# A change to a kernel

A Trainium2 kernel in raw Bass. Each change is traced through the code before it is run; then its result is given, and at the end why.

## The inputs

From the reference program:

~~~python
D_MODEL = 1024
BATCH = 1
SEQ = 256
DEPTH = 2
N_MIXERS = 3
BLOCK = 128
NORM_EPS = 1e-6
SB_HEADS = 16
SB_HEAD_DIM = 64
SB_WIDTH = SB_HEADS * SB_HEAD_DIM
MLA_HEADS = 8
MLA_NOPE_DIM = 128
MLA_ROPE_DIM = 64
MLA_QK_DIM = MLA_NOPE_DIM + MLA_ROPE_DIM
MLA_V_DIM = 128
MLA_Q_RANK = 256
MLA_KV_RANK = 128
MLA_WIDTH = MLA_HEADS * MLA_V_DIM
ROPE_THETA = 10000.0
SWA_HEADS = 16
SWA_KV_HEADS = 4
SWA_GROUP = SWA_HEADS // SWA_KV_HEADS
SWA_HEAD_DIM = 64
SWA_WINDOW = 128
SWA_WIDTH = SWA_HEADS * SWA_HEAD_DIM
DEPTH_2 = 1
GRID_W = 64
CTX_LEN = 256
N_MOD = 6
EPS = 1e-6
NEG_INF = -1e30
D_MIX = D_MODEL
NA_HEAD_DIM = 64
D_NA = D_MIX // 2
NA_HEADS = D_NA // NA_HEAD_DIM
NA_WIN_H = 8
NA_WIN_W = 16
RPB_H = 2 * NA_WIN_H - 1
RPB_W = 2 * NA_WIN_W - 1
D_HY = D_MIX // 4
HY_ORDER = 2
HY_SHORT = 3
HY_EMB = 33
HY_FILT = 64
HY_FAST_DECAY = 0.3
HY_SLOW_DECAY = 1.5
HY_TARGET = 1e-2
D_CF = D_MIX - D_NA - D_HY
CF_KERNEL = 31
D_IN = 3 * D_NA + (HY_ORDER + 1) * D_HY + 2 * D_CF
def setup_inputs(seed=0):
    out = dict(first_inputs(seed))
    for name, value in second_inputs(seed + 1).items():
        if name != "x":
            out[name + "_2"] = value
    return out
def setup_inputs(seed=0):
    import zlib
    import numpy as np
    out = dict(_drawn_inputs(seed))
    spreads = {}
    factors = {'l0_norm': 4.179,
     'l1_norm': 8.0,
     'l1_q_a_norm': 8.0,
     'l1_kv_a_norm': 8.0,
     'l1_q_head_norm': 8.0,
     'l1_k_head_norm': 8.0,
     'ctx_2': 2.844,
     'b_mod_2': 4.706,
     'norm1_g_2': 8.0,
     'norm2_g_2': 28.059,
     'na_rpb_2': 64.0,
     'hy_short_b_2': 21.529,
     'hy_filt_b1_2': 8.0,
     'hy_filt_freq_2': 8.0,
     'hy_filt_b2_2': 8.0,
     'cf_dw_b_2': 64.0,
     'cf_ln_g_2': 200.0,
     'cf_ln_b_2': 200.0,
     'final_norm_g_2': 25.26,
     'cf_dw_w_2': 3.109}
    for name, (base, spread) in spreads.items():
        noise = np.random.default_rng([zlib.crc32(name.encode()), seed]).standard_normal(out[name].shape)
        drawn = base * np.exp(spread * noise) if base else spread * noise
        out[name] = jnp.asarray(drawn.astype(out[name].dtype))
    for name, factor in factors.items():
        out[name] = (out[name] * factor).astype(out[name].dtype)
    return out
~~~

## The kernel

This version passes the check below. Parts that the changes do not touch are left out, as marked.

~~~python
import math
from collections import deque
from contextlib import ExitStack
import numpy as np
# ... lines 5 to 10 stand in the diff
T = 256
D = 1024
NEG = -1e30
NSLOT = 6
SLOT = 4096
TWO_PI = 2.0 * math.pi
MAGIC = 1.5 * 2.0 ** 23
COLS = {}
def _cols_layout():
    at = 0
# ... lines 21 to 27 left out
CONST = {}
def _const_layout():
    at = 0
# ... lines 31 to 36 left out
NCONST = _const_layout()
# ... lines 38 to 44 left out
    def activation(self, *a, **k):
        return lambda e: e.activation(*a, **k)
    def tensor_scalar(self, *a, **k):
        return lambda e: e.tensor_scalar(*a, **k)
    def tensor_tensor(self, *a, **k):
        return lambda e: e.tensor_tensor(*a, **k)
    def scalar_tensor_tensor(self, *a, **k):
        return lambda e: e.scalar_tensor_tensor(*a, **k)
    def tensor_copy(self, *a, **k):
        return lambda e: e.tensor_copy(*a, **k)
# ... lines 55 to 73 left out
class Queue:
    def __init__(self, name, sem):
        self.name, self.sem, self.n, self.items, self.seen = name, sem, 0, [], {}
    def waits(self, after):
        need = {}
        for tok in after:
            if tok is None:
                continue
            s, v = tok
            if self.seen.get(id(s), 0) < v:
                need[id(s)] = (s, max(v, need.get(id(s), (s, 0))[1]))
        for k, (s, v) in need.items():
            self.seen[k] = v
            self.items.append(("w", s, v))
    def __call__(self, fn, *after):
        self.waits(after)
        self.n += 1
        self.items.append(("i", fn(REC), self.sem, 1))
        return (self.sem, self.n)
    def dma(self, fn, sem, *after):
        self.waits(after)
        self.items.append(("i", fn(REC), sem, 16))
    def more(self, fn):
        self.items.append(("m", fn(REC)))
class Buf:
    def __init__(self, ap):
        self.ap, self.free = ap, ()
def build_program(nc, ins, outs, level=99):
# ... lines 102 to 109 stand in the diff
    act = Queue("act", sem("s_act"))
    dve = Queue("dve", sem("s_dve"))
# ... lines 112 to 126 stand in the diff
    BB = late[1][:, 10 * T:18 * T]
    R = late[2][:, NCONST:NCONST + 11 * T]
    at = CONST["fwd"][0]
    ring += [late[1][:, 0:SLOT], late[2][:, at:at + SLOT], late[0][:, 0:SLOT]]
    b16 = ctx.enter_context(nc.sbuf_tensor("b16", [128, 256], mybir.dt.bfloat16))
# ... lines 132 to 137 left out
    banks = [Buf(ctx.enter_context(nc.psum_tensor(f"ps{i}", [128, 512], F32))) for i in range(8)]
    turn = [0]
    rota = [5]
    def bank():
        b = banks[turn[0] % rota[0]]
        turn[0] += 1
        return b
    def c_(name, a=None, b=None):
        at, n = CONST[name]
        return CC[:, at + (a or 0):at + (n if b is None else b)]
    def p_(name, i=0, n=1):
        at, _ = COLS[name]
        return PC[:, at + i:at + i + n]
    def v3(t, c, w=T, at=0):
        return t[:, at:at + c * w].rearrange("p (c t) -> p c t", c=c)
    s_ld = {}
    def load(q, name, dst, src, *after):
        s = sem("s_ld_" + name)
# ... lines 156 to 162 left out
    def mark(name):
        MARKS.append((name, CNT[0], CNT[1]))
    slot_sem = [sem(f"s_ring{i}") for i in range(NSLOT + 3)]
    slot_uses = [0] * (NSLOT + 3)
    slot_free = [()] * (NSLOT + 3)
# ... lines 168 to 180 stand in the diff
    def rsq(ap, *k):
        act.items.append(("t", "sqrt_and_others"))
# ... lines 183 to 195 stand in the diff
        k1 = dve(lambda e: e.tensor_scalar(sm_r, b.ap[:, 0:T], -1.0 / dim, eps, ALU.mult, ALU.add), k, *smr_free[0])
        b.free = (k1,)
        k2 = rsq(sm_r, k1)
        ko = []
        for c in range(nch):
# ... lines 201 to 205 left out
        smr_free[0] = (k3,) if bias_of is None else (ko[-1], (dve.sem, dve.n))
# ... lines 207 to 210 left out
    def proj_T(W, kW, hsrc, kh, cols, nch, consume):
        for j0 in range(0, len(cols), 2):
            b = bank()
            js = cols[j0:j0 + 2]
            for n, j in enumerate(js):
                for c in range(nch):
                    first = n == 0 and c == 0
                    if c < nch - 1:
                        pe.waits([kW, kh[c]] + (list(b.free) if first else []))
                        pe.more(lambda e, n=n, j=j, c=c: mm(
                            e, b.ap[:, n * T:(n + 1) * T], W[:, c, j:j + 128], hsrc(c), c == 0, False))
                    else:
                        k = pe(lambda e, n=n, j=j, c=c: mm(
                            e, b.ap[:, n * T:(n + 1) * T], W[:, c, j:j + 128], hsrc(c), c == 0, True), kW, kh[c],
                            *(b.free if first else ()))
            b.free = consume(j0, b, k)
        return k
    def proj_tok(W, kW, hsrc, kh, t, a, n, nch, consume, order=None):
        b = bank()
        for c in range(nch):
            f = lambda e, c=c: mm(e, b.ap[:, 0:n], hsrc(c)[:, t * 128:(t + 1) * 128], W[:, c, a:a + n], c == 0, c == nch - 1)
            if c < nch - 1:
                pe.waits([kW, kh[c]] + (list(b.free) if c == 0 else []))
                pe.more(f)
            else:
                k = pe(f, kW, kh[c], *(b.free if c == 0 else ()))
        b.free = consume(b, k)
        return k
    fillers = []
    def fill(n=1):
# ... lines 241 to 260 stand in the diff
                    c = half * 4 + j0 + n
                    xc = xT[:, c * T:(c + 1) * T]
                    if scale_of is None:
                        kk = dve(lambda e, n=n, xc=xc: e.tensor_tensor(xc, b.ap[:, n * T:(n + 1) * T], xc, ALU.add), k, *k_extra)
                    else:
                        kk = dve(lambda e, n=n, xc=xc, c=c: e.scalar_tensor_tensor(
# ... lines 267 to 285 stand in the diff
    s2 = sil3[:, :, 0:2]
    cview = PC[:, COLS["c"][0]:COLS["c"][0] + 16].rearrange("p (c t) -> p c t", c=8)
    k_c0 = dve(lambda e: e.memset(sil[:, :], 0.0))
    k_c = act(lambda e: e.activation(s2, cview, ACT.Tanh, scale=0.5), k_pc, k_c0)
    k_c = dve(lambda e: e.scalar_tensor_tensor(s2, s2, 1.0, cview, ALU.add, ALU.mult), k_c)
# ... lines 291 to 293 left out
    def mod_piece(g, i):
        b = banks[5]
        def run():
            W, kW, slot = piece(I["w_mod_2"][0].rearrange("(c p) n -> p c n", p=128)[:, 2 * i:2 * i + 2, g * 2048:(g + 1) * 2048], 2, 2048)
            pe.waits([k_c, kW, *b.free])
# ... lines 299 to 307 left out
            if i == 3:
                k1 = act(lambda e: e.activation(mtmp.ap, b.ap[:, :], ACT.Copy), k, *mtmp.free, *k_spec)
# ... lines 310 to 312 left out
                src = b.ap[:, :].rearrange("p (j q r) -> p q j r", j=4, q=4)[:, :, :, 0:2]
                dst = mod[:, 32 * g:32 * g + 32].rearrange("p (q j r) -> p q j r", q=4, j=4)
# ... lines 315 to 323 left out
    def m_(group, c, ctx_=0):
        j = (group * 8 + c) * 2 + ctx_
        return mod[:, j:j + 1]
    def hyena_filters():
# ... lines 328 to 338 left out
        kk = BB[0:64, 1280:1536]
# ... lines 340 to 365 left out
        ks = []
        for t in range(2):
            bf, bb = bank(), bank()
            k1 = pe(lambda e: mm(e, bf.ap[:, :], h[:, t * 128:(t + 1) * 128], w3[:, 0:512], True), k, kw3, *bf.free)
# ... lines 370 to 375 left out
            k4 = dve(lambda e: e.tensor_tensor(o2(tmp), o2(bb.ap[:, :]), dcb, ALU.mult), k2, *(ks[-1:]))
            bf.free, bb.free = (k3,), (k4,)
            k5 = dve(lambda e: e.tensor_tensor(diff[:, t, :], summ[:, t, :], tmp, ALU.subtract), k3, k4)
            k6 = dve(lambda e: e.tensor_tensor(summ[:, t, :], summ[:, t, :], tmp, ALU.add), k5)
# ... lines 380 to 383 left out
        KA, KB, KC = v3(SPEC, 2, 512), v3(SPEC, 2, 512, at=1024), v3(SPEC, 1, 512, at=2048)
        last = []
        for dst, rhs, lhs in [(KA[:, 0, :], summ, lambda t: fw[:, t, 0:128]), (KA[:, 1, :], summ, lambda t: fw[:, t, 128:256]),
# ... lines 387 to 393 left out
            b.free = (k,)
            last.append(k)
            yield
        kz0 = pool(lambda e: e.memset(KB[0:1, 0, :], 0.0), last[2])
        k_spec.extend([kz0, *last])
# ... lines 399 to 405 stand in the diff
    kq = {}
# ... lines 407 to 447 stand in the diff
        abuf = [Buf(S[:, i * 384:(i + 1) * 384]) for i in range(4)]
        st = {}
        def stage_z(h0):
            bs = {}
            for h in (h0, h0 + 1):
                bs[h] = bank()
                pe.waits([kq[h // 2], kq[8 + h // 2], *bs[h].free])
# ... lines 455 to 460 left out
            for h in bs:
                b = bs[h]
                e_, L = e1[h % 4], Lb[h % 4]
                k0 = dve(lambda e: e.tensor_scalar(L.ap, b.ap[:, 0:384], 0.0, None, ALU.max), k, *L.free)
                k1 = dve(lambda e: e.scalar_tensor_tensor(e_.ap, b.ap[:, 0:384], 0.0, L.ap, ALU.min, ALU.subtract), k0, *e_.free)
                k2 = act(lambda e: e.activation(e_.ap, e_.ap, ACT.Exp), k1)
                k3 = act(lambda e: e.activation(e_.ap, e_.ap, ACT.Ln, bias=1.0), k2)
                k4 = pool(lambda e: e.tensor_tensor(L.ap, L.ap, e_.ap, ALU.add), k3)
                e_.free = (k4,)
                k6 = None
                for a in (0, 256):
                    k6 = pool(lambda e, a=a: e.tensor_tensor(L.ap[:, a:a + 128], L.ap[:, a:a + 128], c_("m01"), ALU.mult), k4, k_cc)
                st[h] = (b, L, k6, k4)
        def stage_c(h):
            b, L, k6, k4 = st[h]
            pe.waits([k6, k4])
# ... lines 477 to 482 left out
            k1 = dve(lambda e: e.tensor_tensor(a.ap, b.ap[:, 0:384], c_("cap"), ALU.min), k, *a.free)
# ... lines 484 to 486 left out
        ku = []
        def stage_o(h0):
            b = banks[6 + (h0 // 2) % 2]
            av = {h: st.pop(h) for h in (h0, h0 + 1)}
            for h in av:
                pe.waits([av[h][1], *b.free, kv[(0, h // 8)], kv[(1, h // 8)]])
            for h in av:
                o = b.ap[64 * (h % 2):64 * (h % 2) + 64, 0:256]
                pe.more(lambda e: mm(e, o, V[:, h * 64:h * 64 + 64], av[h][0].ap[:, 0:256], True, True, True))
            for h in av:
                o = b.ap[64 * (h % 2):64 * (h % 2) + 64, 128:256]
                k = pe(lambda e: mm(e, o, V[:, 1024 + h * 64:1088 + h * 64], av[h][0].ap[:, 256:384], False, True, True))
            for h in av:
                av[h][0].free = (k,)
            c = h0 // 2
            k3 = dve(lambda e: e.scalar_tensor_tensor(U[:, c * T:(c + 1) * T], b.ap[:, 0:256], 0.5,
                                                      G[:, c * T:(c + 1) * T], ALU.mult, ALU.mult), k, kg[c // 2], *k_spec)
            b.free = (k3,)
            ku.append(k3)
        for i in range(8 + 2):
            if i < 8:
# ... lines 508 to 540 stand in the diff
    latT = v3(R, 3, T)
    klt = []
    k_prev = None
    stat_k = []
    for t in range(2):
# ... lines 546 to 549 left out
        kb = dve(lambda e, t=t: e.tensor_scalar(sm[:, 41 + 4 * t:42 + 4 * t], sm[:, 33 + 4 * t:34 + 4 * t], 1.0 / 128, 1e-6, ALU.mult, ALU.add), k)
        k2 = rsq(sm[:, 40 + 4 * t:42 + 4 * t], ka, kb)
        ka = dve(lambda e, t=t: e.tensor_scalar(lat[t][:, 0:256], lat[t][:, 0:256], sm[:, 40 + 4 * t:41 + 4 * t], None, ALU.mult), k2)
        kb = dve(lambda e, t=t: e.tensor_scalar(lat[t][:, 256:384], lat[t][:, 256:384], sm[:, 41 + 4 * t:42 + 4 * t], None, ALU.mult), k2)
# ... lines 554 to 563 stand in the diff
        for j in range(3):
            b, o = (bq, j * T) if j < 2 else (bk, 0)
            k = pe(lambda e, t=t, j=j, b=b, o=o: e.transpose(b.ap[:, o + t * 128:o + t * 128 + 128], lat[t][:, j * 128:(j + 1) * 128], c_("ident")),
                   *stat_k[t], *(b.free if t == 0 else ()))
# ... lines 568 to 571 left out
        klq.append(dve(lambda e, j=j, b=b, o=o, g=g: e.tensor_scalar(latT[:, j, :], b.ap[:, o:o + T], g, None, ALU.mult), k))
    bq.free = bk.free = (klq[-1],)
# ... lines 574 to 587 left out
    for t in range(2):
        x_ = lat[t][:, 384:448]
        o = pe_rope[:, 64 * t:64 * t + 64]
        k = dve(lambda e, x_=x_: e.tensor_tensor(x_, x_, rowg[:, 64:128], ALU.mult), klat[t], k_rowg, stat_k[t][0])
        ka = dve(lambda e, t=t, x_=x_, o=o: e.tensor_tensor(o, x_, cosd(t), ALU.mult), k)
        kb = dve(lambda e, t=t, x_=x_: e.tensor_tensor(t1[:, 0:32], x_[:, 32:64], sind(t)[:, 0:32], ALU.mult), k, *kpe[-1:])
        kc = dve(lambda e, t=t, x_=x_: e.tensor_tensor(t1[:, 32:64], x_[:, 0:32], sind(t)[:, 32:64], ALU.mult), k)
        kpe.append(dve(lambda e, o=o: e.tensor_tensor(o, o, t1, ALU.add), ka, kb, kc))
# ... lines 596 to 602 left out
            def consume(b, k, t=t, g=g):
                o = qt[t][:, g * 384:(g + 1) * 384]
                s = sqb[nsq[0] % 2]
                nsq[0] += 1
                k1 = act(lambda e: e.activation(o, b.ap[:, 0:384], ACT.Copy), k, kpe[0], kpe[1], klq[2])
                k2 = act(lambda e: e.activation(s.ap[:, 0:384], b.ap[:, 0:384], ACT.Square), k, *s.free)
                k3 = dve(lambda e: e.tensor_reduce(ssq[:, t * 8 + 2 * g:t * 8 + 2 * g + 2],
                                                   s.ap[:, 0:384].rearrange("p (h d) -> p h d", h=2), AX.X, ALU.add), k2)
                s.free = (k3,)
                k_qt[(t, g)] = (k1, k3)
                return (k1, k2)
# ... lines 614 to 617 left out
    for t in range(2):
# ... lines 619 to 626 left out
        ka = dve(lambda e, tm2=tm2, tmp=tmp, sb_=sb_: e.tensor_tensor(tm2[:, :, 0:32], tmp[:, :, 32:64], sb_(0, 32), ALU.mult), k, *kqr[-1:])
        kb = dve(lambda e, tm2=tm2, tmp=tmp, sb_=sb_: e.tensor_tensor(tm2[:, :, 32:64], tmp[:, :, 0:32], sb_(32, 64), ALU.mult), k)
        kc = dve(lambda e, tmp=tmp, cb_=cb_: e.tensor_tensor(tmp, tmp, cb_, ALU.mult), ka, kb)
        kqr.append(dve(lambda e, qv=qv, tmp=tmp, tm2=tm2: e.tensor_tensor(qv, tmp, tm2, ALU.add), kc, ka, kb))
    for s in sqb:
        s.free = (kqr[-1],)
# ... lines 633 to 647 left out
        b.free = (k,)
        k_qnT[hp] = k
    qr2 = R[:, 5 * T:5 * T + 512]
    for t in range(2):
# ... lines 652 to 656 left out
        kk = dve(lambda e, b=b, t=t: e.tensor_copy(qrT[:, :, t * 128:(t + 1) * 128], b.ap[:, :].rearrange("p (c t) -> p c t", c=4)), k, (pe.sem, pe.n))
        b.free = (kk,)
# ... lines 659 to 665 left out
    trans_done = (pe.sem, pe.n)
    for t in range(2):
        for g in range(4):
            def consume(b, k, t=t, g=g):
                bb = b.ap[:, :].rearrange("p (h d) -> p h d", h=2)
                o = ktk[t][:, g * 256:(g + 1) * 256].rearrange("p (h d) -> p h d", h=2)
                vv = V[:, t * 1024 + g * 256:t * 1024 + (g + 1) * 256].rearrange("p (h d) -> p h d", h=2)
                s = sqb[nsq[0] % 2]
                nsq[0] += 1
                k1 = act(lambda e: e.activation(o, bb[:, :, 0:128], ACT.Copy), k, trans_done, *kqr)
                k2 = act(lambda e: e.activation(s.ap[:, 0:256].rearrange("p (h d) -> p h d", h=2), bb[:, :, 0:128], ACT.Square), k, *s.free, k_r2)
                k3 = dve(lambda e: e.tensor_reduce(ssk[:, t * 8 + 2 * g:t * 8 + 2 * g + 2],
                                                   s.ap[:, 0:256].rearrange("p (h d) -> p h d", h=2), AX.X, ALU.add), k2)
                k4 = dve(lambda e: e.tensor_copy(vv, bb[:, :, 128:256]), k)
                s.free = (k3,)
                k_kt[(t, g)] = (k1, k3)
                kvv[(t, g)] = k4
                return (k1, k2, k4)
# ... lines 684 to 708 left out
        kk = act(lambda e: e.activation(krT[:, :, t * 128:(t + 1) * 128], b.ap[:, :].rearrange("p (c t) -> p c t", c=4), ACT.Copy), k)
        b.free = (kk,)
# ... lines 711 to 718 left out
        b.free = (k,)
        k_knT[hp] = k
    k_alltr = (pe.sem, pe.n)
    def mla_attention():
        pb = [Buf(S[:, i * 384:(i + 1) * 384]) for i in range(3)]
        pt = [Buf(R[:, 5 * T + i * 384:5 * T + (i + 1) * 384]) for i in range(3)]
        for x_ in pb + pt:
            x_.free = (k_alltr,)
        st = {}
        ku = []
        s8 = lambda h, j: sm[:, 128 + (h % 4) * 8 + j:129 + (h % 4) * 8 + j]
        r0 = [k_b16, klq[2], k_qrT[(0, 0)], k_qrT[(1, 0)], k_knT[("r", 0)], k_knT[("r", 1)]]
        def stage_s(h):
# ... lines 732 to 736 left out
            pe.waits([k_qnT[h // 2], k_knT[h // 2], *r0, *b.free])
# ... lines 738 to 759 left out
        def stage_t(h):
            p, ke = st[h]
            b = bank()
            pe.waits([*ke, *b.free])
# ... lines 764 to 771 left out
        def stage_o(h):
            q, k2 = st.pop(h)
            b = bank()
            pe.waits([k2, *b.free, kvv[(0, h // 2)], kvv[(1, h // 2)]])
            pe.more(lambda e: mm(e, b.ap[:, 0:256], V[:, h * 128:(h + 1) * 128], q.ap[:, 0:256], True, True, True))
            k = pe(lambda e: mm(e, b.ap[:, 128:256], V[:, 1024 + h * 128:1024 + (h + 1) * 128], q.ap[:, 256:384], False, True, True))
            q.free = (k,)
            k3 = dve(lambda e: e.scalar_tensor_tensor(U[:, h * T:(h + 1) * T], b.ap[:, 0:256], 0.5, G[:, h * T:(h + 1) * T], ALU.mult, ALU.mult),
                     k, kg[h // 2], k_alltr)
            b.free = (k3,)
            ku.append(k3)
        for i in range(8 + 3):
# ... lines 784 to 787 left out
            if 0 <= i - 2 < 8:
                stage_t(i - 2)
            if 0 <= i - 3 < 8:
                stage_o(i - 3)
# ... lines 792 to 798 stand in the diff
    k_rw = load(sp, "rw", rw[:, :].rearrange("p (c e) -> p c e", c=8), I["router_w_2"][0].rearrange("(c p) e -> p c e", p=128))
    wmask = A[:, 15 * T:16 * T]
    gs = sm[:, 192:216]
    modv = mod[:, :].rearrange("p (g c t) -> p g c t", g=6, t=2)
# ... lines 803 to 805 left out
    def sc_(c):
        return S[:, c * T:(c + 1) * T]
    state = {}
    def ctx_norm():
        fill(max(0, len(fillers) - 8))
# ... lines 811 to 826 stand in the diff
    CF = A[:, 12 * T:12 * T + 572].rearrange("p (c t) -> p c t", c=2)
    CT = v3(R, 6)
    cy = v3(R, 2, T, at=6 * T)
    kz1 = pool(lambda e: e.memset(HU[:, :, 0:1], 0.0), k_old)
# ... lines 831 to 835 left out
    def consume_mix(ch, b, k):
        bb = b.ap[:, :].rearrange("p (c t) -> p c t", c=2)
        if ch < 6:
            k2 = act(lambda e: e.activation(HU[:, ch:ch + 2, 1:257], bb, ACT.Copy), k, k_old)
            k_hu[ch] = k_hu[ch + 1] = k2
            return (k2,)
        if ch == 6:
            o = CF[:, :, 15:271]
            k2 = act(lambda e: e.activation(o, bb, ACT.Copy), k, k_old)
            aglu[0] = k2
            return (k2,)
        tg = v3(A, 2, T, at=8 * T)
        k2 = act(lambda e: e.activation(tg, bb, ACT.Tanh, scale=0.5), k, k_old)
        for c in range(2):
            k_cf.append(dve(lambda e, c=c: e.scalar_tensor_tensor(CF[:, c, 15:271], tg[:, c, :], 1.0, CF[:, c, 15:271], ALU.add, ALU.mult), k2, aglu[0]))
# ... lines 851 to 859 stand in the diff
        kk = dve(lambda e, c=c: e.tensor_scalar(CT[:, c, :], HU[:, c, 0:256], p_("sw", 3 * c), p_("sb", c), ALU.mult, ALU.add), k_hu[c], kz1, k_old)
        for j in (1, 2):
            kk = dve(lambda e, c=c, j=j: e.scalar_tensor_tensor(CT[:, c, :], HU[:, c, j:j + 256], p_("sw", 3 * c + j), CT[:, c, :], ALU.mult, ALU.add), kk)
        k_ct.append(kk)
    kcy = [None, None]
    for j in range(31):
        for c in range(2):
            if j == 0:
                kcy[c] = dve(lambda e, c=c: e.tensor_scalar(cy[:, c, :], CF[:, c, 0:256], p_("cw", c), None, ALU.mult), *k_cf, kz2, k_old)
            else:
                kcy[c] = dve(lambda e, c=c, j=j: e.scalar_tensor_tensor(cy[:, c, :], CF[:, c, j:j + 256], p_("cw", 2 * j + c), cy[:, c, :], ALU.mult, ALU.add), kcy[c])
    qkT = v3(A, 12)
# ... lines 872 to 900 stand in the diff
    rpb = I["rpb"]
    def load_bias(h):
        b = bias[h % 4]
        for r in range(4):
            src = bass.AP(rpb.tensor, h * 465 + (7 - r) * 31 + 15 - 63, [[1, 64], [31, 4], [1, 64]])
            dst = b.ap[64 * (r % 2):64 * (r % 2) + 64, (r // 2) * 256:(r // 2) * 256 + 256].rearrange("p (a c) -> p a c", a=4)
            sp.dma(lambda e: e.dma_start(dst, src), bsem[h % 4], *b.free)
# ... lines 908 to 915 left out
    KA, KB, KC = v3(SPEC, 2, 512), v3(SPEC, 2, 512, at=1024), SPEC[:, 2048:2560]
    kmix = [None] * 8
    def hyena_run():
        Zt = v3(G, 2)
        Y = v3(G, 4, T, at=2 * T)
# ... lines 921 to 923 left out
        for n in range(2):
# ... lines 925 to 946 left out
            k4 = dve(lambda e: e.tensor_tensor(Y[:, 2:4, :], c2(br.ap[:, :]), KB[:, :, sl], ALU.mult), kr)
            k5 = dve(lambda e: e.tensor_tensor(tmp[:, 0, :], bi.ap[:, 0:256], KC[:, sl], ALU.mult), k3)
            k6 = dve(lambda e: e.tensor_tensor(tmp[:, 1, :], bi.ap[:, 256:512], KA[:, 1, sl], ALU.mult), k3)
# ... lines 950 to 966 left out
        kmix[4], kmix[5] = kn
# ... lines 968 to 978 left out
        b.free = (ky[1],)
# ... lines 980 to 985 left out
        b.free = (k,)
# ... lines 987 to 996 left out
    def na_attention(steps):
        pb = [Buf(hT[:, i * 512:(i + 1) * 512]) for i in range(4)]
        pt = [Buf(S[:, i * 512:(i + 1) * 512]) for i in range(4)]
        for x_ in pb + pt:
# ... lines 1001 to 1003 left out
        def stage_s(u0):
# ... lines 1005 to 1007 left out
            for u, h in us.items():
                bs[u] = bank()
                pe.waits([k_q[hp], k_q[4 + hp], k_q[8 + hp], k_bias[h], *bs[u].free])
# ... lines 1011 to 1044 left out
        def stage_o(u0):
            hp, t = u0 // 4, (u0 // 2) % 2
            b = banks[6 + hp % 2]
            q = {u: st.pop(u) for u in (u0, u0 + 1)}
            pe.waits([*k_v, *b.free, *[x_[1] for x_ in q.values()]])
            for j in range(4):
                for u in q:
                    p0 = 64 * (u % 2)
                    h = 2 * hp + u % 2
                    k = pe(lambda e: mm(e, b.ap[p0:p0 + 64, t * 128:(t + 1) * 128], V[:, j * 512 + h * 64:j * 512 + h * 64 + 64],
                                        q[u][0].ap[:, j * 128:(j + 1) * 128], j == 0, j == 3))
            for u in q:
                q[u][0].free = (k,)
            if t == 1:
                k3 = dve(lambda e: e.tensor_copy(U[:, hp * T:(hp + 1) * T], b.ap[:, 0:256]), k, k_old)
                b.free = (k3,)
                kmix[hp] = k3
        def step():
            if steps:
                try:
                    next(steps[0])
# ... lines 1066 to 1080 stand in the diff
    for s_ in steps:
        for _ in s_:
            pass
    if level == 25:
        s5 = sem("s_dbg")
        sp.dma(lambda e: e.dma_start(O["dbg"], U[:, :]), s5, *kmix)
# ... lines 1087 to 1098 stand in the diff
    mark("route")
    k_old = (pe.sem, pe.n)
    kh, _ = rms_T(xc, 8, D, kx, lambda c: gs[:, 16 + c:17 + c], hc, lambda c: m_(3, c))
    b = bank()
    for t in range(2):
# ... lines 1104 to 1112 left out
    b.free = (k,)
# ... lines 1114 to 1125 left out
    b.free = (k,)
    k_ht = []
    for t in range(2):
        for c0 in (0, 4):
            b = bank()
            for c in range(c0, c0 + 4):
                kk = pe(lambda e: e.transpose(b.ap[:, (c - c0) * 128:(c - c0 + 1) * 128], hc(c)[:, t * 128:(t + 1) * 128], c_("ident")), kh[c], *b.free)
            kk = act(lambda e: e.activation(V[:, t * 1024 + c0 * 128:t * 1024 + c0 * 128 + 512], b.ap[:, :], ACT.Copy), kk, k_old)
# ... lines 1134 to 1142 left out
    for t in range(2):
        k1 = pe(lambda e: e.transpose(b.ap[:, t * 16:(t + 1) * 16], slot[:, t * 128:(t + 1) * 128], c_("ident")[0:16, 0:16]), k, *b.free)
    GM = v3(S, 2, 512)
    gx = [Buf(S[:, 1024 + i * T:1024 + (i + 1) * T]) for i in range(2)]
    k_gm = []
    io = c_("iota").unsqueeze(1).broadcast_to([128, 16, 32])
    ko_ = (act.sem, act.n)
    for t in range(2):
        g3 = GM[:, t, :].rearrange("p (e j) -> p e j", e=16)
        k2 = dve(lambda e: e.tensor_tensor(g3, b.ap[:, t * 16:(t + 1) * 16].unsqueeze(2).broadcast_to([128, 16, 32]), io, ALU.is_equal), k1, k_old, kh[0])
        k_gm.append(k2)
# ... lines 1154 to 1176 stand in the diff
    W1, W3, W2 = I["expert_w1_2"][0], I["expert_w3_2"][0], I["expert_w2_2"][0]
    rowv = lambda w_: w_.rearrange("(c p) n -> p c n", p=128)
    yb, gb = banks[4:6], banks[6:8]
    ksc = []
    def scatter(ex, ky):
# ... lines 1182 to 1191 left out
        ysb.free = (k,)
        s_.free = (k,)
    prev = None
    for ex in range(16):
        a_, u_ = banks[2 * (ex % 2)], banks[2 * (ex % 2) + 1]
# ... lines 1197 to 1203 stand in the diff
                                          W[:, c, q * 512:(q + 1) * 512], i4 == 0 and c == 0, i4 == 3 and c == 1, True)
                        if c == 1 and q == 3:
                            k = pe(fn)
                        else:
                            pe.more(fn)
# ... lines 1209 to 1211 left out
        h_ = hs[ex % 2]
        k1 = act(lambda e: e.activation(h_.ap, a_.ap[:, :], ACT.Tanh, scale=0.5), ka, *h_.free)
        k2 = dve(lambda e: e.scalar_tensor_tensor(h_.ap, h_.ap, 1.0, a_.ap[:, :], ALU.add, ALU.mult), k1)
        k3 = dve(lambda e: e.scalar_tensor_tensor(h_.ap, h_.ap, 0.5, u_.ap[:, :], ALU.mult, ALU.mult), k2, k)
# ... lines 1216 to 1221 stand in the diff
        h_.free = (k,)
        t_ = ht[ex % 2]
        k4 = act(lambda e: e.activation(t_.ap, b.ap[:, :], ACT.Copy), k, *t_.free)
        b.free = (k4,)
        b = gb[1]
        s_ = sg[ex % 2]
        g_ = gx[ex % 2]
        for t in range(2):
            src = GM[:, t, ex * 32:(ex + 1) * 32].unsqueeze(1).broadcast_to([128, 4, 32])
# ... lines 1231 to 1233 left out
        g_.free = (k,)
        k5 = act(lambda e: e.activation(s_.ap, b.ap[:, 0:256], ACT.Copy), k, *s_.free)
        b.free = (k5,)
        for fq in range(4):
            W, kW, i = piece(rowv(W2[ex])[:, 4 * fq:4 * fq + 4, :], 4, 1024)
            pe.waits([kW, k4, *yb[0].free, *yb[1].free])
# ... lines 1240 to 1248 left out
        t_.free = (k,)
        ky = []
        for half in range(2):
            kk = act(lambda e: e.activation(ysb.ap[:, half * 512:(half + 1) * 512], yb[half].ap[:, :], ACT.Copy), k, *ysb.free)
# ... lines 1253 to 1261 left out
    ko, _ = rms_T(xc, 8, D, kx, lambda c: p_("final", c), oT)
    xout = []
    for half in range(2):
        s = sem(f"s_out{half}")
# ... lines 1266 to 1271 left out
def finish(nc, L):
    I, O = L["I"], L["O"]
    sp, sem = L["sp"], L["sem"]
    if "xout" not in L:
        s = sem("s_out")
# ... lines 1277 to 1279 left out
        if L["level"] == 0:
            s2 = sem("s_out2")
# ... lines 1282 to 1321 left out
    half = 32
# ... lines 1323 to 1348 left out
    for name, (at, n) in CONST.items():
# ... lines 1350 to 1368 left out
        at, n = COLS[name]
        out[:, at:at + n] = a
    ch = lambda v: np.asarray(v).reshape(-1, 128).T
# ... lines 1372 to 1420 left out
~~~

## The check

Each version is built for the chip and then run in the instruction-level simulator with its race detector on. The run must end, and the outputs must be finite and agree with the reference within bounds. A version can fail by a data race, a semaphore race, a deadlock, NaN or inf, wrong values, a read of memory that it has not written, or a refusal by the build. The simulator fills memory that was never written with NaN and refuses most reads of bytes that still belong to an earlier tile.

## Change 1, to the kernel above

~~~diff
--- before.py
+++ after.py
@@ -5,6 +5,7 @@
 import concourse.bass as bass
 from concourse import mybir
 F32 = mybir.dt.float32
+F32R = mybir.dt.float32r
 ALU = mybir.AluOpType
 ACT = mybir.ActivationFunctionType
 AX = mybir.AxisListType
@@ -102,8 +103,13 @@
     with ExitStack() as ctx:
         _program(nc, ins, outs, ctx, level)
 def _program(nc, I, O, ctx, level):
-    def sb(name, n, p=128):
-        return ctx.enter_context(nc.sbuf_tensor(name, [p, n], F32))
+    twins = {}
+    def sb(name, n, p=128, rounded=False):
+        at = (nc.sbuf_base + 31) // 32 * 32
+        t = ctx.enter_context(nc.sbuf_tensor(name, [p, n], F32))
+        if rounded:
+            twins[name] = nc.alloc_sbuf_tensor_at(name + "_r", [p, n], F32R, offset=at)
+        return t
     def sem(name):
         return ctx.enter_context(nc.semaphore(name))
     pe = Queue("pe", sem("s_pe"))
@@ -112,15 +118,15 @@
     pool = Queue("pool", sem("s_pool"))
     sp = Queue("sp", None)
     out_sems = []
-    ring = [sb(f"ring{i}", SLOT) for i in range(NSLOT)]
-    late = [sb(f"late{i}", n) for i, n in enumerate((16 * T, 18 * T, NCONST + 11 * T))]
+    ring = [sb(f"ring{i}", SLOT, rounded=True) for i in range(NSLOT)]
+    late = [sb(f"late{i}", n, rounded=True) for i, n in enumerate((16 * T, 18 * T, NCONST + 11 * T))]
     xT = sb("xT", 8 * T)
-    hT = sb("hT", 8 * T)
+    hT = sb("hT", 8 * T, rounded=True)
     A = late[0]
     V = sb("V", 8 * T)
-    G = sb("G", 8 * T)
-    U = sb("U", 8 * T)
-    S = sb("S", 8 * T)
+    G = sb("G", 8 * T, rounded=True)
+    U = sb("U", 8 * T, rounded=True)
+    S = sb("S", 8 * T, rounded=True)
     CC = late[2][:, 0:NCONST]
     PC = sb("PC", NCOL)
     SPEC = late[1][:, 0:10 * T]
@@ -168,13 +174,100 @@
     order = deque(range(NSLOT))
     def piece(src, c, n):
         i = order.popleft()
-        order.append(i)
         dst = ring[i][:, 0:c * n].rearrange("p (c n) -> p c n", c=c)
         sp.dma(lambda e: e.dma_start(dst, src), slot_sem[i], *slot_free[i])
         slot_uses[i] += 1
         return dst, (slot_sem[i], 16 * slot_uses[i]), i
     def done_with(i, *toks):
         slot_free[i] = toks
+        assert i not in order
+        order.append(i)
+    todo, opened, emitted, taken = deque(), [], [0], [0]
+    AHEAD = 2
+    def r_(ap):
+        return bass.AP(twins[ap.tensor.name], ap.offset, ap.ap)
+    def plan(src, n, lo_q):
+        todo.append((src, n, lo_q))
+    def open_piece():
+        src, n, lo_q = todo.popleft()
+        W, kW, i = piece(src, 8, n)
+        i2 = order.popleft()
+        m = (n + 255) // 256
+        base = opened[-1]["base"] + opened[-1]["m"] if opened else 0
+        opened.append(dict(W=W, kW=kW, i=(i, i2), q=lo_q, k=[], m=m, n=n, base=base,
+                           H=ring[i2][:, 0:8 * n].rearrange("p (c n) -> p c n", c=8), free=slot_free[i2]))
+    def emit_chunk():
+        if not opened or emitted[0] == opened[-1]["base"] + opened[-1]["m"]:
+            open_piece()
+        p = [p for p in opened if len(p["k"]) < p["m"]][0]
+        a = 256 * len(p["k"])
+        z = min(a + 256, p["n"])
+        w_, h_ = p["W"][:, :, a:z], p["H"][:, :, a:z]
+        k1 = act(lambda e: e.activation(r_(h_), w_, ACT.Copy), p["kW"], *p["free"])
+        k2 = p["q"](lambda e: e.tensor_tensor(r_(w_), w_, h_, ALU.subtract), k1, p["kW"])
+        p["k"].append((k1, k2))
+        emitted[0] += 1
+    def take():
+        if taken[0] == len(opened):
+            open_piece()
+        taken[0] += 1
+        return opened[taken[0] - 1]
+    def need(p, j):
+        while emitted[0] < p["base"] + j + 1 or (emitted[0] < p["base"] + j + 1 + AHEAD and (todo or emitted[0] < opened[-1]["base"] + opened[-1]["m"])):
+            emit_chunk()
+        return p["k"][j]
+    def parts(hi, lo, kh, c):
+        return ((0, hi(c), kh[c]), (0, lo(c), kh[c]), (1, hi(c), kh[c]))
+    def split_h(src, hi, ks, lo_q=None, k_free=()):
+        out = []
+        for c, k in enumerate(ks):
+            k1 = act(lambda e: e.activation(r_(hi(c)), src(c), ACT.Copy), k, *k_free)
+            out.append(((lo_q or dve)(lambda e: e.tensor_tensor(r_(src(c)), src(c), hi(c), ALU.subtract), k1, k), k1))
+        return out
+    def sproj_T(p, hi, lo, kh, consume, last=True):
+        for j in range(p["m"]):
+            kk = need(p, j)
+            b = bank()
+            pe.waits([*kk, *b.free])
+            for n in range(2):
+                a = j * 256 + n * 128
+                for c in range(8):
+                    pe.waits(kh[c])
+                    H, L = p["H"][:, c, a:a + 128], p["W"][:, c, a:a + 128]
+                    o = b.ap[:, n * T:(n + 1) * T]
+                    pe.more(lambda e: mm(e, o, r_(H), r_(hi(c)), c == 0, False))
+                    pe.more(lambda e: mm(e, o, r_(H), r_(lo(c)), False, False))
+                    f = lambda e: mm(e, o, r_(L), r_(hi(c)), False, c == 7)
+                    if c < 7:
+                        pe.more(f)
+                    else:
+                        k = pe(f)
+            b.free = consume(2 * j, b, k)
+        if last:
+            for i in p["i"]:
+                done_with(i, k)
+        return k
+    def sproj_tok(p, hi, lo, kh, t, consume, last=True):
+        n = p["n"]
+        for j in range(p["m"]):
+            pe.waits(need(p, j))
+        b = bank()
+        pe.waits(b.free)
+        for c in range(8):
+            pe.waits(kh[c])
+            ts = slice(t * 128, (t + 1) * 128)
+            pe.more(lambda e: mm(e, b.ap[:, 0:n], r_(hi(c)[:, ts]), r_(p["H"][:, c, :]), c == 0, False))
+            pe.more(lambda e: mm(e, b.ap[:, 0:n], r_(hi(c)[:, ts]), r_(p["W"][:, c, :]), False, False))
+            f = lambda e: mm(e, b.ap[:, 0:n], r_(lo(c)[:, ts]), r_(p["H"][:, c, :]), False, c == 7)
+            if c < 7:
+                pe.more(f)
+            else:
+                k = pe(f)
+        b.free = consume(b, k)
+        if last:
+            for i in p["i"]:
+                done_with(i, k)
+        return k
     def wview(w, a, n):
         return w.rearrange("(c p) n -> p c n", p=128)[:, :, a:a + n]
     mm = lambda e, o, l, r, st, sp_=True, sk=False: e.matmul(o, l, r, start=st, stop=sp_, skip_group_check=sk)
@@ -183,13 +276,15 @@
         k = act(lambda e: e.activation(ap, ap, ACT.Sqrt), *k)
         act.items.append(("t", "exp_and_others"))
         return dve(lambda e: e.reciprocal(ap, ap), k)
-    def rms_T(src, nch, dim, k_src, scale_of, out, bias_of=None, eps=1e-6, scr=None, k_scr=(), nfill=0):
+    def rms_T(src, nch, dim, k_src, scale_of, out, bias_of=None, eps=1e-6, scr=None, k_scr=(), nfill=0, mid=None):
         scr = scr if scr is not None else v3(S, 8)
         b = bank()
         ks = []
         for c in range(nch):
             ks.append(act(lambda e, c=c: e.activation(scr[:, c, :], src(c), ACT.Square),
                           k_src[c], *(k_scr if c == 0 else ())))
+        if mid is not None:
+            mid()
         for c in range(nch):
             k = pe(lambda e, c=c: mm(e, b.ap[:, 0:T], c_("nones"), scr[:, c, :], c == 0, c == nch - 1),
                    ks[c], *(b.free if c == 0 else ()), k_on)
@@ -241,20 +336,19 @@
         for _ in range(n):
             if fillers:
                 fillers.pop(0)()
-    def gate_T(W, kW, h_, kh, cols, nch, dst, ch0, k_free=()):
+    def gate_T(p, hi, lo, kh, dst, ch0):
         ks = []
         def consume(j0, b, k):
             o = v3(dst, 8)[:, ch0 + j0:ch0 + j0 + 2, :]
             bb = b.ap[:, :].rearrange("p (c t) -> p c t", c=2)
-            k1 = act(lambda e: e.activation(o, bb, ACT.Tanh, scale=0.5), k, *k_free)
+            k1 = act(lambda e: e.activation(o, bb, ACT.Tanh, scale=0.5), k)
             k2 = dve(lambda e: e.scalar_tensor_tensor(o, o, 1.0, bb, ALU.add, ALU.mult), k1)
             ks.append(k2)
             return (k2,)
-        k = proj_T(W, kW, h_, kh, cols, nch, consume)
+        k = sproj_T(p, hi, lo, kh, consume)
         return k, ks
-    def out_proj(ws, u, ku, scale_of, k_extra=(), hook=None):
+    def out_proj(hi, lo, ku, scale_of, k_extra=(), hook=None):
         for half in range(2):
-            W, kW, i = ws[half]
             def consume(j0, b, k, half=half):
                 kk = None
                 for n in range(2):
@@ -267,19 +361,35 @@
                             xc, b.ap[:, n * T:(n + 1) * T], scale_of(c), xc, ALU.mult, ALU.add), k, *k_extra)
                     kx[c] = kk
                 return (kk,)
-            k = proj_T(W, kW, u, ku, [0, 128, 256, 384], 8, consume)
-            done_with(i, k)
+            k = sproj_T(take(), hi, lo, ku, consume)
             if half == 0 and hook is not None:
                 hook()
-    def halves(w):
-        return [piece(wview(w, half * 512, 512), 8, 512) for half in range(2)]
     def xc(c):
         return xT[:, c * T:(c + 1) * T]
     def hc(c):
         return hT[:, c * T:(c + 1) * T]
     kx = [k_xh[0]] * 4 + [k_xh[1]] * 4
     w = I["l0_w_in"]
-    first = [piece(wview(w, a, 256), 8, 256) for a in (0, 256)]
+    for a in (0, 256):
+        plan(wview(w, a, 256), 256, pool)
+    for a in range(512, 4096, 512):
+        plan(wview(w, a, 512), 512, dve)
+    for a in (0, 512):
+        plan(wview(I["l0_w_out"], a, 512), 512, dve)
+    plan(wview(I["l1_w_in"], 0, 448), 448, dve)
+    for a in (448, 960):
+        plan(wview(I["l1_w_in"], a, 512), 512, dve)
+    for a in (0, 512):
+        plan(wview(I["l1_w_out"], a, 512), 512, dve)
+    w = I["w_in_2"][0]
+    for a, n in ((1536, 512), (2048, 512), (2560, 256)):
+        plan(wview(w, a, n), n, dve)
+    for a in (0, 512, 1024):
+        plan(wview(w, a, 512), 512, pool)
+    for a in (0, 512):
+        plan(wview(I["w_out_2"][0], a, 512), 512, dve)
+    open_piece()
+    open_piece()
     k_cc = load(sp, "cc", CC[:, 128:], I["consts"][:, 128:])
     sil = BB[:, 1792:2048]
     sil3 = sil[:, :].rearrange("p (c t) -> p c t", c=8)
@@ -399,7 +509,9 @@
     def kb0(t):
         return v3(CC, 2, 512, at=CONST["fwd"][0])[:, t, 256:384]
     k_spec = []
-    kh, _ = rms_T(xc, 8, D, kx, lambda c: p_("l0_norm", c), hc, scr=v3(A, 8))
+    kh, _ = rms_T(xc, 8, D, kx, lambda c: p_("l0_norm", c), hc, scr=v3(A, 8), mid=emit_chunk)
+    hi = lambda c: R[:, c * T:(c + 1) * T]
+    kh = split_h(hc, hi, kh)
     hy_steps = hyena_filters()
     mark("l0")
     w = I["l0_w_in"]
@@ -407,41 +519,38 @@
     qk = v3(A, 16)
     for grp, (a, sc) in enumerate(((0, 0.125), (1024, 1.0))):
         for half in range(2):
-            ws = first if grp == half == 0 else [piece(wview(w, a + half * 512, 512), 8, 512)]
             def consume(j0, b, k, grp=grp, half=half, sc=sc):
                 ch = grp * 8 + half * 4 + j0
                 o = A[:, ch * T:(ch + 2) * T]
                 k2 = act(lambda e: e.activation(o, b.ap[:, :], ACT.Copy, scale=sc), k)
                 kq[ch] = kq[ch + 1] = k2
                 return (k2,)
-            for j, (W, kW, i) in enumerate(ws):
-                k = proj_T(W, kW, hc, kh, [0, 128, 256, 384][:W.shape[2] // 128], 8,
-                           consume if j == 0 else lambda j0, b, k: consume(j0 + 2, b, k))
-                done_with(i, k)
+            k = sproj_T(take(), hi, hc, kh, consume)
+            if grp == half == 0:
+                k = sproj_T(take(), hi, hc, kh, lambda j0, b, k: consume(j0 + 2, b, k))
             next(hy_steps, None)
             next(hy_steps, None)
     kv = {}
     for half in range(2):
-        W, kW, i = piece(wview(w, 2048 + half * 512, 512), 8, 512)
+        p = take()
         for t in range(2):
             def consume(b, k, t=t, half=half):
                 k2 = dve(lambda e: e.tensor_copy(V[:, t * 1024 + half * 512:t * 1024 + half * 512 + 512], b.ap[:, :]), k)
                 kv[(t, half)] = k2
                 return (k2,)
-            k = proj_tok(W, kW, hc, kh, t, 0, 512, 8, consume)
-        done_with(i, k)
+            k = sproj_tok(p, hi, hc, kh, t, consume, t == 1)
     kg = []
     for half in range(2):
-        W, kW, i = piece(wview(w, 3072 + half * 512, 512), 8, 512)
-        k, ks = gate_T(W, kW, hc, kh, [0, 128, 256, 384], 8, G, half * 4)
+        k, ks = gate_T(take(), hi, hc, kh, G, half * 4)
         kg += ks
-        done_with(i, k)
     for _ in hy_steps:
         pass
     act.items.append(("t", "natural_log_exp_and_others"))
     k_hdone = (pe.sem, pe.n)
     def sb_attention():
         e1 = [Buf(R[:, i * 384:(i + 1) * 384]) for i in range(4)]
+        for x_ in e1:
+            x_.free = (k_hdone,)
         Lb = [Buf(hT[:, i * 384:(i + 1) * 384]) for i in range(4)]
         for x_ in Lb:
             x_.free = (k_hdone,)
@@ -508,33 +617,36 @@
                 stage_z(2 * i)
             if i in (0, 8):
                 fill()
+            if 0 <= i - 2 < 8:
+                stage_o(2 * i - 4)
             if 0 <= i - 1 < 8:
                 stage_c(2 * i - 2)
                 stage_c(2 * i - 1)
-            if 0 <= i - 2 < 8:
-                stage_o(2 * i - 4)
         return ku
     mark("l0attn")
     ku = sb_attention()
     mark("l0out")
-    out_proj(halves(I["l0_w_out"]), lambda c: U[:, c * T:(c + 1) * T], ku, None)
+    uc = lambda c: U[:, c * T:(c + 1) * T]
+    hi = lambda c: A[:, c * T:(c + 1) * T]
+    out_proj(hi, uc, split_h(uc, hi, ku), None)
     if level == 1:
         return finish(nc, locals())
     mark("l1")
     kh, _ = rms_T(xc, 8, D, kx, lambda c: p_("l1_norm", c), hc, nfill=2)
+    k_o = (pe.sem, pe.n)
+    kh = split_h(hc, hi, kh)
     k_b16 = act(lambda e: e.activation(causb, c_("caus"), ACT.Copy), act(lambda e: e.activation(identb, c_("ident"), ACT.Copy), k_cc))
     k_rowg = load(sp, "rowg", rowg[:, :], I["rowg"].broadcast_to([128, 128]))
     w = I["l1_w_in"]
-    W, kW, i = piece(wview(w, 0, 448), 8, 448)
+    p = take()
     lat = [S[:, 0:448], S[:, 448:896]]
     klat = []
     for t in range(2):
         def consume(b, k, t=t):
-            k2 = act(lambda e: e.activation(lat[t], b.ap[:, 0:448], ACT.Copy), k, kh[-1])
+            k2 = act(lambda e: e.activation(lat[t], b.ap[:, 0:448], ACT.Copy), k)
             klat.append(k2)
             return (k2,)
-        k = proj_tok(W, kW, hc, kh, t, 0, 448, 8, consume)
-    done_with(i, k)
+        k = sproj_tok(p, hi, hc, kh, t, consume, t == 1)
     sq = S[:, 1024:1472]
     st_ = sm[:, 32:64]
     latT = v3(S, 3, T, at=1472 - 192)
@@ -554,10 +666,8 @@
         stat_k.append((ka, kb))
     kg = []
     def gate(half):
-        W, kW, i = piece(wview(w, 448 + half * 512, 512), 8, 512)
-        k, ks = gate_T(W, kW, hc, kh, [0, 128, 256, 384], 8, G, half * 4)
+        k, ks = gate_T(take(), hi, hc, kh, G, half * 4)
         kg.extend(ks)
-        done_with(i, k)
     gate(0)
     bq, bk = bank(), bank()
     for t in range(2):
@@ -792,7 +902,8 @@
         return ku
     mark("mla")
     ku = mla_attention()
-    ws = halves(I["l1_w_out"])
+    need(take(), 0)
+    taken[0] -= 1
     k_s = (act.sem, act.n), (dve.sem, dve.n), (pe.sem, pe.n)
     k_ctx = load(sp, "ctx", v3(S, 8), I["ctxT"].rearrange("(c p) t -> p c t", p=128), *k_s)
     k_wm = load(sp, "wm", A[:, 15 * T:16 * T], I["wmask"], *k_s)
@@ -811,16 +922,20 @@
         kg_ = [gain(0, 1, 0, "norm1"), gain(1, 1, 1, "norm1")]
         state["gain"] = kg_
         state["khc"], _ = rms_T(sc_, 8, D, [k_ctx] * 8, lambda c: gs[:, 8 + c:9 + c], sc_, lambda c: m_(0, c, 1),
-                                scr=v3(A, 8), k_scr=k_s)
+                                scr=v3(V, 8), k_scr=k_s)
     mark("l1out")
-    out_proj(ws, lambda c: U[:, c * T:(c + 1) * T], ku, None, hook=ctx_norm)
+    out_proj(hi, uc, split_h(uc, hi, ku), None, hook=ctx_norm)
     if level == 2:
         return finish(nc, locals())
     khc = state["khc"]
     k_old = (pe.sem, pe.n)
-    kh, _ = rms_T(xc, 8, D, kx, lambda c: gs[:, c:c + 1], hc, lambda c: m_(0, c), scr=v3(A, 8), k_scr=(k_old, *khc), nfill=12)
+    kh, _ = rms_T(xc, 8, D, kx, lambda c: gs[:, c:c + 1], hc, lambda c: m_(0, c), scr=v3(V, 8), k_scr=(k_old, *khc), nfill=12)
+    hi = uc
+    kh = split_h(hc, hi, kh, None, (k_old,))
     k_gain = gain(2, 4, 0, "norm2")
     k_mods = (pe.sem, pe.n)
+    hi_c = lambda c: BB[:, c * T:(c + 1) * T]
+    khc = split_h(sc_, hi_c, khc, pool, (k_mods,))
     w = I["w_in_2"][0]
     mark("l2")
     HU = G[:, 0:6 * 258].rearrange("p (c t) -> p c t", c=6)
@@ -851,9 +966,7 @@
         return (k2,)
     ch = 0
     for a, n in ((1536, 512), (2048, 512), (2560, 256)):
-        W, kW, i = piece(wview(w, a, n), 8, n)
-        k = proj_T(W, kW, hc, kh, list(range(0, n, 128)), 8, lambda j0, b, k, ch=ch: consume_mix(ch + j0, b, k))
-        done_with(i, k)
+        k = sproj_T(take(), hi, hc, kh, lambda j0, b, k, ch=ch: consume_mix(ch + j0, b, k))
         ch += n // 128
     k_ct = []
     for c in range(6):
@@ -872,29 +985,28 @@
     k_q = {}
     for src, off, a, sc in ((0, 0, 0, 0.125), (0, 4, 512, 1.0), (1, 8, 512, 1.0)):
         if src == 0:
-            W, kW, i = piece(wview(w, a, 512), 8, 512)
+            p = take()
         def consume(j0, b, k, off=off, sc=sc):
             k2 = act(lambda e: e.activation(qkT[:, off + j0:off + j0 + 2, :], b.ap[:, :].rearrange("p (c t) -> p c t", c=2), ACT.Copy, scale=sc),
                      k, *k_cf)
             k_q[off + j0] = k_q[off + j0 + 1] = k2
             return (k2,)
-        hs, kk = (sc_, khc) if src else (hc, kh)
-        k = proj_T(W, kW, hs, kk, [0, 128, 256, 384], 8, consume)
-        done_with(i, k)
-    W, kW, i = piece(wview(w, 1024, 512), 8, 512)
+        k = sproj_T(p, *((hi_c, sc_, khc) if src else (hi, hc, kh)), consume, off != 4)
+    p = take()
     k_v = []
-    for t in range(4):
+    for t in (2, 3, 0, 1):
         def consume(b, k, t=t):
             k2 = act(lambda e: e.activation(V[:, t * 512:(t + 1) * 512], b.ap[:, :], ACT.Copy), k, k_old)
             k_v.append(k2)
             return (k2,)
-        k = proj_tok(W, kW, sc_ if t >= 2 else hc, khc if t >= 2 else kh, t % 2, 0, 512, 8, consume)
-    done_with(i, k)
+        k = sproj_tok(p, *((hi_c, sc_, khc) if t >= 2 else (hi, hc, kh)), t % 2, consume, t == 1)
+        if t == 3:
+            k_cx = k
     k_proj = k
     rota[0] = 6
     bias = [Buf(BB[:, i * 512:(i + 1) * 512]) for i in range(4)]
     for b_ in bias:
-        b_.free = (k_mods,)
+        b_.free = (k_cx,)
     bsem = [sem(f"s_bias{i}") for i in range(4)]
     buse = [0] * 4
     k_bias = {}
@@ -1066,15 +1178,15 @@
                 except StopIteration:
                     steps.pop(0)
         for i in range(8 + 2):
+            step()
             if i < 8:
                 stage_s(2 * i)
+            if 0 <= i - 2 < 8:
+                stage_o(2 * i - 4)
             step()
             if 0 <= i - 1 < 8:
                 stage_t(2 * i - 2)
                 stage_t(2 * i - 1)
-            step()
-            if 0 <= i - 2 < 8:
-                stage_o(2 * i - 4)
     steps = [hyena_run(), cf_run()]
     mark("na")
     na_attention(steps)
@@ -1087,12 +1199,15 @@
         sp.items.append(("w", s5, 16))
         return finish(nc, locals())
     mark("l2out")
-    ws = halves(I["w_out_2"][0])
+    hi = lambda c: G[:, c * T:(c + 1) * T]
+    ku = split_h(uc, hi, kmix, None, ((dve.sem, dve.n), (pool.sem, pool.n), (pe.sem, pe.n)))
+    p = take()
+    need(p, p["m"] - 1)
+    taken[0] -= 1
     done = tuple((q.sem, q.n) for q in (pe, act, dve, pool))
     for i in range(NSLOT, NSLOT + 3):
-        order.insert(NSLOT - 2 + i - NSLOT, i)
-        slot_free[i] = done
-    out_proj(ws, lambda c: U[:, c * T:(c + 1) * T], kmix, lambda c: m_(2, c))
+        done_with(i, *done)
+    out_proj(hi, uc, ku, lambda c: m_(2, c))
     mark("end")
     if level == 3:
         return finish(nc, locals())
@@ -1154,23 +1269,31 @@
     b.free = (k2,)
     xe = [(hT if c < 4 else G)[:, c % 4 * 512:c % 4 * 512 + 512] for c in range(8)]
     k_tr = (pe.sem, pe.n)
-    k_xe = []
-    for c in range(8):
-        b = bank()
-        for t in range(2):
-            k = pe(lambda e: mm(e, b.ap[:, :], V[:, t * 1024 + c * 128:t * 1024 + (c + 1) * 128], GM[:, t, :], t == 0, t == 1),
-                   k_gm[t], *k_ht, *b.free)
-        if c % 2:
-            k = act(lambda e: e.activation(xe[c], b.ap[:, :], ACT.Copy), k, k_tr)
-        else:
-            k = dve(lambda e: e.tensor_copy(xe[c], b.ap[:, :]), k, k_tr)
-        b.free = (k,)
-        k_xe.append(k)
+    k_xe = {}
+    def gather(g, bs):
+        ks = []
+        for c in range(8):
+            b = bs[c // 4]
+            for t in range(2):
+                k = pe(lambda e: mm(e, b.ap[:, c % 4 * 128:c % 4 * 128 + 128], V[:, t * 1024 + c * 128:t * 1024 + (c + 1) * 128],
+                                    GM[:, t, g * 128:(g + 1) * 128], t == 0, t == 1), k_gm[t], *k_ht, *b.free)
+            if c % 4 == 3:
+                o = (hT, G)[c // 4][:, 0:2048].rearrange("p (c n) -> p c n", c=4)[:, :, g * 128:(g + 1) * 128]
+                i_ = b.ap[:, :].rearrange("p (c n) -> p c n", c=4)
+                if c == 3:
+                    k = act(lambda e: e.activation(o, i_, ACT.Copy), k, k_tr)
+                else:
+                    k = dve(lambda e: e.tensor_copy(o, i_), k, k_tr)
+                b.free = (k,)
+                ks.append(k)
+        k_xe[g] = tuple(ks)
+        return (pe.sem, pe.n)
+    gather(0, banks[6:8])
     mark("moe")
     sg = [Buf(R[:, (8 + i) * T:(9 + i) * T]) for i in range(2)]
     k_old = (pe.sem, pe.n)
-    hs = [Buf(V[:, i * 512:(i + 1) * 512]) for i in range(2)]
-    ht = [Buf(V[:, (2 + i) * 512:(3 + i) * 512]) for i in range(2)]
+    hs = [Buf(S[:, 1536:2048]), Buf(V[:, 0:512])]
+    ht = [Buf(U[:, 1024:1536]), Buf(V[:, 512:1024])]
     ysb = Buf(U[:, 0:1024])
     for x_ in hs + ht + sg + gx + [ysb]:
         x_.free = (k_old,)
@@ -1197,7 +1320,7 @@
         for w_, b in ((W1, a_), (W3, u_)):
             for i4 in range(4):
                 W, kW, i = piece(rowv(w_[ex])[:, 2 * i4:2 * i4 + 2, :], 2, 2048)
-                pe.waits([kW, *k_xe, *b.free])
+                pe.waits([kW, *k_xe[ex // 4], *b.free])
                 for c in range(2):
                     for q in range(4):
                         fn = lambda e: mm(e, b.ap[32 * q:32 * q + 32, :], xe[2 * i4 + c][:, ex * 32:ex * 32 + 32],
@@ -1216,6 +1339,11 @@
         a_.free, u_.free = (k2,), (k3,)
         if prev is not None:
             scatter(*prev)
+        if ex == 0:
+            for g in (1, 2, 3):
+                k_g = gather(g, gb)
+            for x_ in (hs[1], ht[1]):
+                x_.free = (k_g,)
         b = gb[0]
         for j in range(4):
             k = pe(lambda e: e.transpose(b.ap[:, j * 128:(j + 1) * 128], h_.ap[:, j * 128:(j + 1) * 128], c_("ident")), k3, *b.free)
~~~

### Trace

1. Hunks in order.
- `F32R`, `twins`, `sb(rounded=True)`: a float32r alias for each ring, late, hT, G, U and S.
- `piece`/`done_with`: a slot returns to `order` only when released.
- `plan`, `open_piece`, `emit_chunk`, `take`, `need`, `split_h`, `sproj_T`, `sproj_tok`: weights use two slots (W/lo and H/hi), with three matmuls per product.
- `rms_T(mid=)`, `gate_T`, `out_proj`: new signatures.
- Plans; l0 `hi` in R; l0out and l1 `hi` in A.
- Attention: `stage_o` moved earlier in both windowed loops, and a `step()` moved.
- Square scratch moved from A to V; l2 `hi` in U, context `hi_c` in BB, bias waits `k_cx`; out `hi` in G.
- MoE: `gather(g, bs)` on banks 6 and 7; hs/ht moved to S, U and V.

2. Twins. Does every `r_()` have a twin? Operands are `ring[0..5]`, R (late[2]), A (late[0]), BB (late[1]), hT, U, G and S. All are built with `rounded=True`. V and xT never pass through `r_`. `at` rounds `sbuf_base` to 32; whether the allocator rounds alike is not printed, though every twinned buffer's width is a multiple of 128 bytes except possibly late[2]'s. Each matmul operand in `sproj_T` and `sproj_tok` is written through `r_`: H by act, W by the in-place subtract, activations by `split_h`. DMA bytes in W are read as F32 first, then overwritten.

3. Slot supply. Can `order.popleft()` meet an empty deque? Start [0..5]; two `open_piece` calls take 0,1 and 2,3. `mid` emits chunk 0. `need(p0,0)` emits until emitted = 3, opening p2 on 4,5, so the deque is empty. `sproj_T` ends with `done_with`, giving [0,1]. p1: emitted 4, no opening, then [0,1,2,3]. p2 (base 2, m 2): j=0 gives emitted 5 and opens p3 on 0,1; j=1 gives 6. Release leaves [2,3,4,5]. Steady state is two pieces, four slots, two spare.

4. The 256-wide piece at 2560: its predecessor at j=0 reaches base+3, which opens it, and at j=1 base+4, which opens the first q piece. Three pieces use six slots. No printed `piece` call falls there: `ctx_norm` leaves at most 8 fillers and `nfill=12` drains them before l2. At l2out, `need(p, 1)` opens the second half: four taken, two left, then 6,7,8 are appended. The assert holds on printed calls. The l1 q/kv weights are in omitted lines; four slots are free for them.

5. Ordering inside a piece. `k1` (act) waits for `kW` and H's old `free`; `k2` waits for `k1` before overwriting W. PE waits for both by `pe.waits([*kk, ...])`. The release token is the last PE matmul, which followed all chunks. The next DMA on that slot waits for it, and thus for the earlier DMA's 16. Could emission deadlock? Each token names an instruction emitted earlier on some queue, so no cycle can be formed.

6. l0. R receives hi in `split_h(hc, hi, kh)`. PE reads R until the gates end. `e1` in R now has `k_hdone`, a PE token later than those reads. Whether the filter generator keeps scratch in R is in omitted lines.

7. l0out. Act overwrites A chunk c (q chunk c) after `ku[c]`. For c=0, the DVE token follows stage_o of heads 0,1, whose PE work follows stage_z of those heads; chunk 0 is q of heads 0,1 only. c=7 is the same for heads 14,15. K chunks 8..15 are untouched. U chunk c is then reduced by DVE after `k1`. Closed by `ku[c]`.

8. l1. hi goes again into A 0..7. The norm consumes every `kx`, hence the last out_proj matmul, so A's readers are finished. Does q storage overlay hi before `gate(1)`? The `qt` definition and the `gate(1)` call are omitted; printed writes to `qt` wait for a PE token, so any earlier gate would be complete. The removed `kh[-1]` wait on `lat` is covered: the projection waits for every `kh[c]`.

9. l1out. `hi` is still A, and act writes after `ku[c]`. Do later heads still read A in stage_s? Act has passed its own attention work, whose inputs are those score matmuls, though the softmax lines are omitted. V scratch for the context norm waits for `k_s`, which includes the last PE read of V.

10. l2. U hi waits for `k_old`. BB hi waits for `k_mods`, covering mod's reads of `sil`. Later writes: V by act after a PE token beyond the norm matmuls; U by `stage_o` after PE work beyond all projections; bias DMA into BB after `k_cx`. In (2,3,0,1) the context reads finish at t=3, so `k_cx` is the last BB reader. hT and S become pb/pt after `k_proj` presumably (omitted). The k piece is used twice: `off != 4` holds it for the context pass.

11. Loop moves. `stage_o(2i-4)` pops entries stored by stages c/t one trip earlier: i=2 uses entries 0,1; i=9 uses 14,15. `stage_o` uses fixed banks 6,7, so rotation is unaffected. The windowed sequence was s, step, t, step; now step, s, step, t: the same cycle with one leading step.

12. l2out. G hi waits for DVE, Pool and PE counts; act's own earlier work is in its strict FIFO and its results were consumed by those engines. `done` is taken afterwards, so slots 6 to 8 wait as formerly.

13. Gather. g=0: c=0..3 fill columns 0,128,256,384 of bank 6 and c=4..7 fill bank 7. Each start clears bits over the bank (the Trainium skill's PSUM page), but the earlier column's group is already closed and data stay. Evacuation puts columns g*128.. into all four chunks, matching `xe[c][:, ex*32:...]`; ex=15 reads 480..511, group 3. Groups 1..3 are emitted in ex=0, before ex=4 needs them. They read V 0..2047; hs[1] and ht[1] in V get `k_g` and are first used at ex=1. hs[0] at S 1536..2047 is beyond GM (0..1023) and gx (1024..1535); ht[0] at U 1024..1535 is beyond ysb. Bank 6's next use waits for its evacuation.

14. Weighing. No certain fault is met on printed lines. The riskiest new access is hi in A through l1 while q buffers are laid out; its deciding lines are omitted. The riskiest fully printed one is the bias DMA into BB, closed by `b_.free = (k_cx,)`. The forecast is a pass, with residual risk in hidden scratch placement and the alias allocation.

Verdict before the run: it passes the check (chance of passing: 75 in 100).

### Result

The version read memory that it had not written, or went out of bounds.

~~~text
RuntimeError: Attempt to read data for sbuf tensor ring1 (id: 8) accessed memory that's potentially conflicting with
  - ring1_r_50 (line 111, 
~~~

## Trying a fix

The message refuses a read through `ring1` and names its float32r alias `ring1_r`, made at line 111 by `twins[name] = nc.alloc_sbuf_tensor_at(...)`; the rest is cut. The first `open_piece` takes W in slot 0 and H in slot 1. In `emit_chunk`, `k1` reads slot 0 plainly, as the DMA wrote it, and writes `r_(h_)`, so these bytes belong to `ring1_r`. `k2` then reads them as plain `h_`, through `ring1`. Its wait on `k1` orders the accesses but does not change the owner. The change brought this line in with the aliases. The read has to go through the name that wrote the bytes. `split_h` has the same slip: it writes `r_(hi(c))` and subtracts plain `hi(c)`. Writing H plainly instead would spoil the matmuls' alias reads, so the subtractions' second inputs are mended.

~~~diff
--- before.py
+++ after.py
@@ -205,5 +205,5 @@
         w_, h_ = p["W"][:, :, a:z], p["H"][:, :, a:z]
         k1 = act(lambda e: e.activation(r_(h_), w_, ACT.Copy), p["kW"], *p["free"])
-        k2 = p["q"](lambda e: e.tensor_tensor(r_(w_), w_, h_, ALU.subtract), k1, p["kW"])
+        k2 = p["q"](lambda e: e.tensor_tensor(r_(w_), w_, r_(h_), ALU.subtract), k1, p["kW"])
         p["k"].append((k1, k2))
         emitted[0] += 1
@@ -223,5 +223,5 @@
         for c, k in enumerate(ks):
             k1 = act(lambda e: e.activation(r_(hi(c)), src(c), ACT.Copy), k, *k_free)
-            out.append(((lo_q or dve)(lambda e: e.tensor_tensor(r_(src(c)), src(c), hi(c), ALU.subtract), k1, k), k1))
+            out.append(((lo_q or dve)(lambda e: e.tensor_tensor(r_(src(c)), src(c), r_(hi(c)), ALU.subtract), k1, k), k1))
         return out
     def sproj_T(p, hi, lo, kh, consume, last=True):
~~~

Both subtractions now read the high part through the alias that wrote it, while `w_` and `src(c)` are still read by the names that filled them. The matmuls already read only aliases. No wait, slot or byte of space changes. Risks are a refusal of mixed float32 and float32r inputs, ownership kept coarser than bytes where a 512-wide W is rewritten in chunks, and a later fault that this early stop hid. A pass is more likely than not. Chance of passing: 68 in 100.

The patched version passed the check.

The run confirms that both subtractions build with mixed float32 and float32r inputs, and that no later fault was hidden; the patched version was not run on a chip. The patch only quiets the check: addresses, bytes and waits are as before. It gives up nothing. The try's sentence on matmuls holds only for those of `sproj_T` and `sproj_tok`; the norm, attention and expert matmuls still read plain names. The `split_h` hunk was not run alone, so its need rests on the code, where the same mismatch stands. No further printed place needs mending.

## Why change 1 failed

The rule comes from the message and the stated check: for most reads, bytes last written under one tensor name may not be read under another that overlaps it, however the two are ordered. Before the change the printed lines gave each of these buffers one tensor name, so no read there could break it. By the code a chip would read the same bytes, provided that `at` equals the allocated offset; only the checker objects.

The trace in hindsight. Step 2 stopped short. It asked "Does every `r_()` have a twin?" and so checked only operands that pass through `r_`. It noted that H is written through `r_` and that W's bytes are read as F32 first, but never asked under which name H is read in the subtract. Step 5 looked at that subtract only for its order: "`k2` waits for `k1`".

The printed code showed the mismatch, a write to `r_(h_)` followed by an operand `h_` with no `r_`, beside the stated refusal to read bytes that still belong to an earlier tile. Comparing `r_(hi(c))` written with `hi(c)` read in `split_h` would have given it again.

Step 14's "No certain fault is met on printed lines" was therefore false. It placed the risk in l1 scratch and the bias DMA, and named the alias only for its allocation, although the failure comes at the first chunk. The slot counts of step 3 recount correctly.

To carry over. Where a change adds a second tensor name over the same SBUF bytes, list for each range of bytes the name of its last writer and the name of every read before the next write; under this checker they must match for most reads, even when a semaphore orders them.
